# A change to a kernel

A Trainium2 kernel in raw Bass. Each change is traced through the code before it is run; then its result is given, and at the end why.

## The inputs

From the reference program:

~~~python
D_MODEL = 2048
BATCH = 1
SEQ = 256
DEPTH = 2
HEAD_DIM = 128
N_HEADS = D_MODEL // HEAD_DIM
N_SB_HEADS = N_HEADS // 2
N_FOX_HEADS = N_HEADS - N_SB_HEADS
Q_BLOCK = 128
POOL_WINDOWS = (2, 4, 8, 16)
N_POOL_GROUPS = len(POOL_WINDOWS)
POOL_GROUP = D_MODEL // N_POOL_GROUPS
D_FF = ((int(8 * D_MODEL / 3) + 255) // 256) * 256
CONV_WIDTH = 3
N_MOD = 6
EPS = 1e-6
N_ATTN_LAYERS = (DEPTH + 1) // 2
N_POOL_LAYERS = DEPTH // 2
kernel_name = "stickbreak_fox_pool_convffn_adaln"
_drawn_inputs = setup_inputs
def setup_inputs(seed: int = 0) -> dict:
    key = jax.random.key(seed)
    ks = jax.random.split(key, 16)
    n = jax.random.normal
    D, F2 = D_MODEL, 2 * D_FF
    return {
        "x": n(ks[0], (BATCH, SEQ, D), jnp.float32),
        "c": n(ks[1], (BATCH, D), jnp.float32),
        "w_mod": n(ks[2], (DEPTH, D, N_MOD * D), jnp.float32) * (0.5 * D ** -0.5),
        "b_mod": n(ks[3], (DEPTH, N_MOD * D), jnp.float32) * 0.02,
        "norm_gain": 1.0 + 0.1 * n(ks[4], (DEPTH, 2, D), jnp.float32),
        "w_attn_in": n(ks[5], (N_ATTN_LAYERS, D, 3 * D + N_FOX_HEADS), jnp.float32) * D ** -0.5,
        "b_forget": jax.random.uniform(ks[6], (N_ATTN_LAYERS, N_FOX_HEADS), jnp.float32, 1.0, 4.0),
        "w_attn_out": n(ks[7], (N_ATTN_LAYERS, D, D), jnp.float32) * D ** -0.5,
        "w_pool": n(ks[8], (N_POOL_LAYERS, N_POOL_GROUPS, POOL_GROUP, POOL_GROUP), jnp.float32) * POOL_GROUP ** -0.5,
        "pool_scale": 1.0 + 0.1 * n(ks[9], (N_POOL_LAYERS, D), jnp.float32),
        "w_up": n(ks[10], (DEPTH, D, F2), jnp.float32) * D ** -0.5,
        "conv_w": n(ks[11], (DEPTH, CONV_WIDTH, F2), jnp.float32) * CONV_WIDTH ** -0.5,
        "conv_b": n(ks[12], (DEPTH, F2), jnp.float32) * 0.02,
        "w_down": n(ks[13], (DEPTH, D_FF, D), jnp.float32) * D_FF ** -0.5,
        "final_gain": 1.0 + 0.1 * n(ks[14], (D,), jnp.float32),
    }
def setup_inputs(seed=0):
    import zlib
    import numpy as np
    out = dict(_drawn_inputs(seed))
    spreads = {}
    factors = {'conv_b': 7.199}
    for name, (base, spread) in spreads.items():
        noise = np.random.default_rng([zlib.crc32(name.encode()), seed]).standard_normal(out[name].shape)
        drawn = base * np.exp(spread * noise) if base else spread * noise
        out[name] = __import__('jax').numpy.asarray(drawn.astype(out[name].dtype))
    for name, factor in factors.items():
        out[name] = (out[name] * factor).astype(out[name].dtype)
    return out
~~~

## The kernel

This version passes the check below. Parts that the changes do not touch are left out, as marked.

~~~python
from contextlib import ExitStack
import concourse.bass as bass
from concourse import mybir
ALU = mybir.AluOpType
ACT = mybir.ActivationFunctionType
F32 = mybir.dt.float32
F32R = mybir.dt.float32r
AX_X = mybir.AxisListType.X
P = 128
NEG = -1.0e30
EPS = 1e-6
ds = bass.ds
def decoder_trunk(nc, x, c, w_mod, b_mod, norm_gain, w_attn_in, b_forget, w_attn_out, w_pool,
                  pool_scale, w_up, conv_w, conv_b, w_down, final_gain, out):
    _, SEQ, D = x.shape
# ... lines 16 to 18 left out
    NF = b_forget.shape[1]
    HD = 128
    QT = SEQ // P
    KT = D // P
    FT = FF // P
    FT2 = 2 * FT
    assert SEQ == 256 and D == 2048 and LAYERS == 2 and NF == 8 and FT == 44
    SCALE = float(HD) ** -0.5
    NH = D // HD
    NSB = NH - NF
    UNIT_K, UNIT_N = 4, 512
    Q_QKV, Q_OUT, Q_UP, Q_DOWN = 12, 4, 2 * FT // 4, FT // 4
    QUAD_OUT = Q_QKV
    QUAD_FFN = [Q_QKV + Q_OUT, Q_QKV + Q_OUT + Q_UP + Q_DOWN + 1]
# ... lines 33 to 38 stand in the diff
    G_POOL = G_FFN[1] - 4
    CHUNKS = w_mod.shape[2] // 512
    SH1, SC1, G1, SH2, SC2, G2 = [16 * n for n in range(6)]
    with ExitStack() as ctx:
        def sb(name, shape, dt=F32):
            return ctx.enter_context(nc.sbuf_tensor(name, shape, dt))
        def sem(name):
            return ctx.enter_context(nc.semaphore(name))
        x_tok = sb("x_tok", [P, QT, D])
        h_hi = sb("h_hi", [P, KT, SEQ], F32R)
        h_lo = sb("h_lo", [P, KT, SEQ], F32R)
        g_hi = sb("g_hi", [P, 16, SEQ], F32R)
        g_lo = sb("g_lo", [P, 16, SEQ], F32R)
        raw = sb("raw", [P, 4, UNIT_K * UNIT_N])
        w_hi = sb("w_hi", [P, 4, 2, UNIT_N], F32R)
        w_lo = sb("w_lo", [P, 4, 2, UNIT_N], F32R)
        mraw = sb("mraw", [P, 4, 2, 512])
        macc = sb("macc", [P, 2, 2, 512])
        prm = sb("prm", [P, 11 * P])
        mods = sb("mods", [P, LAYERS * 96])
        amul = sb("amul", [P, 2 * LAYERS, KT])
        gps = sb("gps", [P, KT])
        cond = sb("cond", [P, KT])
        ssq = sb("ssq", [P, 2 * LAYERS + 1, QT, 4])
        nrm = sb("nrm", [P, 2 * LAYERS + 1, 4, QT])
        scrap = sb("scrap", [P, 1])
        ident = sb("ident", [P, P])
        ones = sb("ones", [P, P])
        negones = sb("negones", [P, P])
        negtri = sb("negtri", [P, P])
        tri = sb("tri", [P, P])
        keep = sb("keep", [P, 384])
        drop = sb("drop", [P, 384])
        dropf = sb("dropf", [P, 384])
# ... lines 73 to 80 stand in the diff
        Fq = sb("Fq", [P, NF, QT])
        fst = sb("fst", [P, 5, NF, QT])
        ps = ctx.enter_context(nc.psum_tensor("ps", [P, 8, 512], F32))
        xnT = work[:, 0:4096].rearrange("p (k t) -> p k t", k=KT)
        xn_first = raw[:, 2:4, :]
# ... lines 86 to 88 left out
        vv = work[:, 2048:3072].rearrange("p (a n) -> p a n", a=QT)
# ... lines 90 to 92 left out
        zs = work[:, 0:2048].rearrange("p (b a n) -> p b a n", b=2, a=QT)
        xn = work[:, 0:2048].rearrange("p (s a n) -> p s a n", s=2, a=QT)
        tmpn = work[:, 2048:3072].rearrange("p (t n) -> p t n", t=4)
        junk = work[:, 2048:3072].rearrange("p (a n) -> p a n", a=QT)
        gated = work[:, 3072:4096].rearrange("p (a n) -> p a n", a=QT)
# ... lines 98 to 120 left out
        def bank_tile(g2, t):
            return ps[:, 2 * g2 + t // 2, (t % 2) * 256:(t % 2) * 256 + 256]
# ... lines 123 to 129 left out
        s_x = sem("x_landed")
        s_wf = sem("wf_landed")
        raw_landed = [sem(f"raw_landed{n}") for n in range(4)]
# ... lines 133 to 137 left out
        prm_ready = sem("prm_ready")
        x_t = sem("x_transposed")
        x_copied = sem("x_copied")
        cond_s = sem("cond_silu")
        hi_ready = sem("hi_ready")
        lo_ready = sem("lo_ready")
        sub_used = sem("sub_used")
# ... lines 145 to 147 left out
        mod_acc = sem("mod_acc")
# ... lines 149 to 158 left out
        gate_fill = sem("gate_fill")
        gate_ready = sem("gate_ready")
        ms_ready = sem("ms_ready")
        rt_ready = sem("rt_ready")
# ... lines 163 to 170 stand in the diff
        z_done = sem("z_done")
        sb_act = sem("sb_act")
        l_ready = sem("l_ready")
        sp_ready = sem("sp_ready")
# ... lines 175 to 196 left out
        for hg in range(4):
# ... lines 198 to 211 left out
        for pos in sorted(SCHED):
# ... lines 213 to 222 left out
        def qkv_unit(pos):
            hg, j = divmod(pos, 12)
            return (hg, "kqv"[j % 3], j // 3) if hg == 0 else (hg, "kqv"[j // 4], j % 4)
        def qkv_slot(g):
            return 2 if g == 2 else g % 2
# ... lines 228 to 233 left out
        def first_chunk(s):
            return 4 * (s % 2) + s // 2
# ... lines 236 to 241 left out
        for pos in range(POS0, 64):
            for ch, j in mod_at(pos):
                if j == 7:
                    MOD_SUM[next(at for at in (pos + 2, pos + 1, *range(pos + 3, 64)) if at not in MOD_SUM and
                                 not any(k == "o" and n not in (13, 15) for k, n in SCHED.get(at, [])))] = ch
# ... lines 247 to 253 left out
        C_POOL = C_MASKS + sum(1 + (2 << gr) - 1 + 4 + 2 for gr in range(4))
        block = ctx.enter_context(nc.Block())
        @block.sync
        def _(sp):
# ... lines 258 to 263 stand in the diff
                         norm_gain.rearrange("l a (r p) -> (l a r) p", p=P)).then_inc(s_prm, 16)
            for l in range(LAYERS):
                sp.dma_start(prow[0:96, (1 + l) * P:(2 + l) * P], rows(b_mod[l])).then_inc(s_prm, 16)
# ... lines 267 to 286 stand in the diff
            for n, (cg, ks) in enumerate(OUT_UNITS):
                load(QUAD_OUT + n // 4, n % 4,
                     w_attn_out[0, 512 * ks:512 * ks + 512, 512 * cg:512 * cg + 512])
            for l in range(LAYERS):
# ... lines 291 to 294 left out
                for g0, n in BLOCKS:
                    with sp.Fori(0, n) as i:
                        for half in range(2):
                            for ks in range(4):
                                load(q + 2 * i + half, ks,
                                     w_up[l, 512 * ks:512 * ks + 512, ds(half * FF + 512 * g0 + 512 * i, 512)])
                    q += 2 * n
                    if n == 4:
                        with sp.Fori(0, 4) as i:
# ... lines 304 to 313 left out
            for b in range(8):
                k0, a = 4 * (b // 2), b % 2
                sp.wait_ge(y_ready, b + 1)
                sp.dma_start(out[0, a * P:(a + 1) * P, k0 * P:(k0 + 4) * P],
                             o_tok[:, a, k0 * P:(k0 + 4) * P]).then_inc(s_out, 16)
            sp.wait_ge(s_out, 16 * 8)
        @block.gpsimd
        def _(pool):
# ... lines 322 to 332 left out
            def early_piece(c_all, c_l, j):
# ... lines 334 to 338 left out
                else:
                    pool.wait_ge(mod_acc, 14 * c_all + 2 * j - 14)
                land(0, c_l, j, mod_slot(2, j), extra_landed[j - 5] if j >= 5 else mod_landed[j])
            def piece(l, c_all, c_l, j):
                if j < 4:
                    if not (isinstance(c_all, int) and c_all == 0):
                        pool.wait_ge(mod_acc, 14 * c_all + 2 * j - 6)
                elif j == 4:
                    pool.wait_ge(mod_first, 2 * c_all + 2)
                else:
                    pool.wait_ge(mod_acc, 14 * c_all + 2 * j - 8)
# ... lines 350 to 382 left out
            for gr in range(4):
# ... lines 384 to 391 left out
                for c0 in (0, 256):
                    pool.wait_ge(consts, steps[0])
                    const(pool.tensor_tensor(pmat[:, gr, c0:c0 + P], pmat[:, gr, c0:c0 + P], ident[:, :],
                                             ALU.subtract))
            assert steps[0] == C_POOL
            pieces(1, 0, CHUNKS)
        @block.tensor
# ... lines 399 to 405 stand in the diff
                        o = bank_tile(g2, t)
                        wh, wl = (w[:, s, kk, t * P:(t + 1) * P] for w in (w_hi, w_lo))
                        ah, al = act_hi[:, k + kk, :], act_lo[:, k + kk, :]
                        st = first and kk == 0 and t % 2 == 0
                        mm(o, wh, ah, start=st, stop=False, skip_group_check=True)
                        mm(o, wh, al, start=False, stop=False, skip_group_check=True)
                        i = mm(o, wl, ah, start=False, stop=last_half and kk == 1, skip_group_check=True)
                i.then_inc(sub_used, 1)
            def unit(q, j, k0, first, last, act_hi, act_lo, g2, h_need=None):
                for h in range(2):
                    if h_need is not None:
                        pe.wait_ge(hlo_ready, h_need + k0 + 2 * h + 2)
                    sub(q, j, h, k0 + 2 * h, last and h == 1, first and h == 0, act_hi, act_lo, g2)
            def unit_tok(q, j, k0, first, last, act_hi, act_lo, g2, h_need=None):
# ... lines 420 to 426 stand in the diff
                        for a in range(QT):
                            o = ps[:, 2 * g2 + a, :]
                            ah, al = (w[:, k, a * P:(a + 1) * P] for w in (act_hi, act_lo))
                            st = first and h == 0 and kk == 0
                            sp_ = last and h == 1 and kk == 1
                            mm(o, ah, w_hi[:, s, kk, :], start=st, stop=False)
# ... lines 433 to 438 stand in the diff
            def mod_sum(c_all, a, o_written):
                pe.wait_ge(mod_added, c_all + 1)
                if not (isinstance(c_all, int) and c_all == 0):
                    pe.wait_ge(mod_ready, c_all)
                if o_written:
                    pe.wait_ge(o_lo, o_written)
                for t in range(4):
                    i = mm(ps[:, 7, 256 + t:257 + t], macc[:, a, 0, t * P:(t + 1) * P], ones[:, 0:1],
                           start=True, stop=True)
                i.then_inc(mod_red, 1)
            def gate_rows(nth, col):
                for cg, bank in enumerate(GATE_BANKS[nth]):
                    if bank in GATE_BANKS[nth][:cg]:
                        pe.wait_ge(gate_ready, 4 * nth + 1)
                    for t in range(4):
                        i = mm(ps[:, bank, t * P:(t + 1) * P], col(4 * cg + t).to_broadcast([P, P]), ident[:, :],
                               start=True, stop=True)
                    i.then_inc(gate_fill, 1)
            def transposes(n):
                for c in range(4):
                    pe.wait_ge(xn_dve, 4 * n + c - 3)
                    pe.wait_ge(xn_act, 4 * n + c - 3)
                    for p in range(2):
# ... lines 462 to 472 left out
                        i.then_inc(x_t, 1)
            pe.wait_ge(consts, C_IDENT)
            pe.wait_ge(s_c, 16)
            nc.tensor.transpose(ps[:, 7, 0:KT], prow[0:KT, 0:P], ident[0:KT, 0:KT]).then_inc(c_t, 1)
# ... lines 477 to 483 left out
            for b in range(8):
                if b >= 4:
                    pe.wait_ge(x_copied, b - 3)
# ... lines 487 to 491 left out
                i.then_inc(x_t, 1)
            pe.wait_ge(prm_ready, 3)
# ... lines 494 to 515 left out
            def suffix_sums(n):
# ... lines 517 to 521 left out
                mm(z[:, 256:384], negtri[:, :], spn[:, 256:384], start=False, stop=True,
                   skip_group_check=True).then_inc(cum_done, 1)
# ... lines 524 to 531 left out
            def head_out(n, mods_written):
# ... lines 533 to 539 left out
                elif n:
                    pe.wait_ge(o_lo, n)
                pe.wait_ge(mod_ready, mods_written)
                pe.wait_ge(bank1_free, 3 * (n // 4) + 3)
                w = weights_buf(n)
                v0, v1 = (vv[:, a, (n % 4) * HD:(n % 4 + 1) * HD] for a in range(QT))
                mm(out_bank(n), v0, w[:, 0:256], start=True, stop=False)
# ... lines 547 to 562 stand in the diff
                pe.wait_ge(f_dve, 2)
                mm(ps[:, 6, 0:NF], tri[:, :], nls[:, 0, :], start=True, stop=True)
                mm(ps[:, 6, NF:2 * NF], ones[:, :], nls[:, 0, :], start=True, stop=False)
                mm(ps[:, 6, NF:2 * NF], tri[:, :], nls[:, 1, :], start=False, stop=True).then_inc(f_done, 1)
            def attention_steps(pos):
# ... lines 568 to 571 left out
                for kind, n in SCHED.get(pos, []):
                    if kind == "z":
                        scores(n)
                    elif kind == "c":
                        (suffix_sums if n < NSB else flip_probs)(n)
                    else:
                        head_out(n, MODS[pos])
                if mod_sum_at(pos) is not None:
                    ch = mod_sum_at(pos)
                    mod_sum(ch, (ch + 1) % 2, o_before(pos))
# ... lines 582 to 606 stand in the diff
                pos = 48 + n
                if n == 6:
                    pe.wait_ge(mod_ready, 12)
                    pe.wait_ge(att_free, len(ALLOC))
# ... lines 611 to 613 left out
                if ks == 0:
                    group_slot_free(G_OUT + cg)
                pe.wait_ge(o_lo, 4 * (ks + 1))
                unit_tok(QUAD_OUT + n // 4, n % 4, 4 * ks, ks == 0, ks == 3, g_hi, g_lo, cg % 2)
# ... lines 618 to 622 left out
            def mlp(l):
# ... lines 624 to 626 left out
                for g0, n in BLOCKS:
                    last_block = n == 3
                    with_mod = l == 0 or g0 == 0
                    with pe.Fori(0, n) as i:
                        for half in range(2):
                            group_slot_free(g + 2 * i + half)
                            pe.wait_ge(t_ready, KT * nm + 4 * half + 4)
                            for ks in range(4):
                                unit(q + 2 * i + half, ks, 4 * ks, ks == 0, ks == 3, h_hi, h_lo, half,
                                     h_need=KT * nm)
                        if with_mod:
                            pe.wait_ge(t_ready, KT * nm + KT)
# ... lines 639 to 646 left out
                    if not last_block:
                        with pe.Fori(0, 2) as i:
                            for half in range(2):
                                group_slot_free(g + 2 * i + half)
                                for ks in range(4):
                                    if l == 0 and half == 1 and ks == 0:
                                        mod_sum(2 * i + ch, 1, NH)
                                    pe.wait_ge(glo_ready, 2 * (gi + g0 + ks + 1))
# ... lines 655 to 661 left out
                    else:
                        for cg in range(4):
                            group_slot_free(g + cg)
                            for ks in range(3):
# ... lines 666 to 668 left out
                                pe.wait_ge(glo_ready, 2 * (gi + g0 + ks + 1))
# ... lines 670 to 672 left out
            pe.wait_ge(t_ready, 2 * KT)
# ... lines 674 to 677 left out
            def pool_project(gr):
                group_slot_free(G_POOL + gr)
                if gr < 2:
                    pe.wait_ge(t_ready, 2 * KT + 4 * gr + 4)
                unit_tok(QUAD_POOL, gr, 4 * gr, True, True, h_hi, h_lo, gr % 2, h_need=2 * KT)
            def pool_tokens(gr):
                pe.wait_ge(bank0_free, G_POOL + gr + 1)
                pe.wait_ge(bank1_free, G_POOL + gr + 1)
                pe.wait_ge(t_ready, 3 * KT)
# ... lines 687 to 691 left out
                mm(pool_bank(gr, 1), pmat[:, gr, 2 * P:3 * P], z1, start=False, stop=True).then_inc(pool_y, 1)
# ... lines 693 to 706 left out
        @block.scalar
        def _(act):
            def A(o, i, f, **kw):
                return nc.scalar.activation(o, i, f, **kw)
# ... lines 711 to 717 stand in the diff
                      ACT.Copy).then_inc(hi_ready, 1)
            def first_products(c_all, a, red):
                act.wait_ge(*mod_landing(c_all, 0))
                if red is not None:
                    act.wait_ge(mod_red, red)
                for kk in range(2):
                    A(macc[:, a, kk, :], mraw[:, 0, kk, :], ACT.Copy,
                      scale=cond[:, kk:kk + 1]).then_inc(mod_first, 1)
            def squares(n, cg):
                for a in range(QT):
                    if n == 0:
                        act.wait_ge(s_x, 16)
                    else:
                        act.wait_ge(x_done, XD[n] + 2 * cg + a + 1)
                        act.wait_ge(sq_ready, 8 * n + 2 * cg + a - 1)
                    A(raw[:, 2 + a, 512 * cg:512 * cg + 512] if n == 0 else junk[:, a, :],
                      x_tok[:, a, 512 * cg:512 * cg + 512], ACT.Square,
                      accum_out=ssq[:, n, a, cg:cg + 1]).then_inc(sq_ready, 1)
            def root(n):
                act.wait_ge(ms_ready, n + 1)
                A(nrm[:, n, 2, :], nrm[:, n, 1, :], ACT.Sqrt).then_inc(rt_ready, 1)
            def sqrt_table():
                A(scrap[:, :], ones[:, 0:1], ACT.Sqrt)
            def gate_copy(nth, cg):
                row = grow_out if nth == 0 else grow_mlp
                act.wait_ge(gate_fill, 4 * nth + cg + 1)
                A(row[:, 512 * cg:512 * cg + 512], ps[:, GATE_BANKS[nth][cg], :], ACT.Copy).then_inc(gate_ready, 1)
            def normalized(n):
                act.wait_ge(rn_ready, n + 1)
                for c in range(4):
                    if c >= 2:
                        act.wait_ge(x_t, 8 * n + 2 * c - 2)
                    A(xn[:, c % 2, 1, :], x_tok[:, 1, 512 * c:512 * c + 512], ACT.Copy,
                      scale=nrm[:, n, 3, 1:2]).then_inc(xn_act, 1)
            def modulate(n, tiles=range(KT)):
                for t in tiles:
                    act.wait_ge(t_ready, n * KT + t + 1)
                    A(h_hi[:, t, :], tmpn[:, t % 4, :] if n else xnT[:, t, :], ACT.Copy).then_inc(hhi_ready, 1)
            act.wait_ge(c_t, 1)
# ... lines 757 to 762 stand in the diff
                    i = A(prm[:, k * P:k * P + ROWS[k]], ps[:, 4 + b, (k - n0) * P:(k - n0) * P + ROWS[k]],
# ... lines 764 to 786 stand in the diff
                if n >= 2:
                    act.wait_ge(sp_ready, n - 1)
                A(L, z, ACT.Abs).then_inc(sb_act, 1)
                act.wait_ge(sb_act, 2 * n + 1)
                A(L, L, ACT.Exp, scale=-1.0).then_inc(sb_act, 1)
                act.wait_ge(sb_act, 2 * n + 2)
                A(L, L, ACT.Ln, bias=1.0).then_inc(l_ready, 1)
            def softmax_exp(n):
                f = n - NSB
                act.wait_ge(bias_ready, f + 1)
                for a, (lo, hi) in enumerate(((0, P), (P, 384))):
                    A(att[:, f % 4, lo:hi], att[:, f % 4, lo:hi], ACT.Exp, bias=fst[:, 2, f, a:a + 1],
# ... lines 799 to 806 left out
            def stick_weights(n):
                act.wait_ge(att_free, ALLOC[("z", n)] + 1)
                A(weights_buf(n), weights_buf(n), ACT.Exp).then_inc(w_ready, 1)
            def head_hi(n):
                act.wait_ge(o_done, n + 1)
                A(g_hi[:, n, :], out_bank(n), ACT.Copy).then_inc(o_hi, 1)
            def attention_steps(pos):
                if pos == 11:
                    act.wait_ge(f_dve, 1)
                    A(fg[:, 1], fg[:, 0], ACT.Abs).then_inc(f_act, 1)
                    act.wait_ge(f_act, 1)
                    A(fg[:, 2], fg[:, 1], ACT.Exp, scale=-1.0).then_inc(f_act, 1)
                    act.wait_ge(f_act, 2)
                    A(fg[:, 3], fg[:, 2], ACT.Ln, bias=1.0).then_inc(f_act, 1)
                for kind, n in SCHED.get(pos, []):
                    if kind == "z":
                        (softplus_tail if n < NSB else softmax_exp)(n)
                    elif kind == "c" and n < NSB:
                        stick_weights(n)
                    elif kind == "o":
                        head_hi(n)
                for kind, n in SCHED.get(pos, []):
                    if kind == "z" and n >= NSB:
                        softmax_scale(n)
            for pos in range(POS0, 64):
                attention_steps(pos)
                if pos == 54:
                    for cg in range(4):
                        gate_copy(0, cg)
                    act.wait_ge(consts, C_ONES)
                    sqrt_table()
# ... lines 838 to 850 stand in the diff
                        else:
                            act.wait_ge(z_done, 4 * hg)
                    for b, bank_free in enumerate((bank0_free, bank1_free)):
                        A(dst[:, 512 * b:512 * b + 512], ps[:, 2 * qkv_slot(g) + b, :], ACT.Copy,
                          scale=SCALE if kind == "q" else 1.0).then_inc(bank_free, 1)
                n = pos - 48
                if n in (6, 7, 11):
                    squares(1, {6: 0, 7: 1, 11: 2}[n])
            split(16, 1)
            def boundary(n, gates):
# ... lines 861 to 863 left out
                squares(n, 3)
# ... lines 865 to 871 left out
            def conv_last_tap(l, used, dst, first_tile, slot, need):
                act.wait_ge(sub_used, used)
                act.wait_ge(gg_ready, need)
                for t in range(4):
                    A(dst[:, t, :], bank_tile(slot, t), ACT.Identity,
                      scale=prm[:, ds(first_tile + CWcol(l, 2) + t, 1)],
                      bias=prm[:, ds(first_tile + CBcol(l) + t, 1)]).then_inc(conv_act, 1)
            def mlp(l):
                q, g, gi = QUAD_FFN[l], G_FFN[l], 11 * l
                ch = 24 if l == 0 else 44
                for g0, n in BLOCKS:
                    with_mod = l == 0 or g0 == 0
                    with act.Fori(0, n) as i:
# ... lines 885 to 894 left out
                        for b in range(2):
                            act.wait_ge((bank0_free, bank1_free)[b], g + 2 * i + 2)
                            A(yg[:, 2 * b:2 * b + 2, :], yg[:, 2 * b:2 * b + 2, :], ACT.Silu).then_inc(silu_done, 1)
                        for b in range(2):
                            act.wait_ge(gg_ready, 2 * i + (2 * (gi + g0) + b + 2))
                            A(g_hi[:, ds(4 * i + 2 * b, 2), :], yg[:, 2 * b:2 * b + 2, :],
                              ACT.Copy).then_inc(ghi_ready, 1)
# ... lines 902 to 933 left out
            for u in range(4):
                split(QUAD_POOL + (u + 2) // 4, (u + 2) % 4)
                act.wait_ge(sub_used, 8 * QUAD_POOL + 2 * u + 2)
                if u >= 2:
                    act.wait_ge(pool_y, u - 1)
                A(zs[:, u % 2, 0, :], ps[:, 2 * (u % 2), :], ACT.Copy).then_inc(bank0_free, 1)
            for cg in range(3):
                squares(3, cg)
            boundary(3, None)
            mlp(1)
            squares(4, 3)
            root(4)
        @block.vector
        def _(dve):
            V = nc.vector
            steps = [0]
            def step(ins):
                ins.then_inc(dve_step, 1)
                steps[0] += 1
# ... lines 953 to 960 stand in the diff
                                    raw[:, j % 4, h * 1024:(h + 1) * 1024].rearrange("p (k n) -> p k n", k=2),
                                    w_hi[:, s, :, :].bitcast(F32), ALU.subtract).then_inc(lo_ready, 1)
            def piece(c_all, j, a):
                if j:
                    dve.wait_ge(*mod_landing(c_all, j))
                    for kk in range(2):
                        k = 2 * j + kk
                        if j == 1:
                            dve.wait_ge(mod_first, 2 * c_all + kk + 1)
                        else:
                            dve.wait_ge(mod_acc, 14 * c_all + k - 3)
                        V.scalar_tensor_tensor(macc[:, a, kk, :], mod_slot(c_all, j)[:, kk, :], cond[:, k:k + 1],
                                               macc[:, a, kk, :], ALU.mult, ALU.add).then_inc(mod_acc, 1)
                if j == 7:
                    dve.wait_ge(mod_acc, 14 * c_all + 14)
                    V.tensor_tensor(macc[:, a, 0, :], macc[:, a, 0, :], macc[:, a, 1, :],
                                    ALU.add).then_inc(mod_added, 1)
            def mod_bias(c_all, l, c_l):
                dve.wait_ge(mod_red, c_all + 1)
                V.tensor_tensor(mods[:, ds(4 * c_l + 96 * l, 4)], ps[:, 7, 256:260],
                                prm[:, ds(P * (1 + l) + 4 * c_l, 4)], ALU.add).then_inc(mod_ready, 1)
            def norm_stats(n):
                dve.wait_ge(sq_ready, 8 * n + 8)
                step(V.reduce_sum(nrm[:, n, 0, :], ssq[:, n, :, :], AX_X))
                V.tensor_scalar(nrm[:, n, 1, :], nrm[:, n, 0, :], 1.0 / D, EPS, ALU.mult, ALU.add).then_inc(ms_ready, 1)
            def norm_rstd(n):
                dve.wait_ge(rt_ready, n + 1)
                V.reciprocal(nrm[:, n, 3, :], nrm[:, n, 2, :]).then_inc(rn_ready, 1)
                dve.wait_ge(rn_ready, n + 1)
            def norm_gain_vec(n, k0=0, k1=KT):
                l, m = n // 2, n % 2
                dve.wait_ge(mod_ready, k1 // 2 if n == 0 else 24 * l + (20 if m else 8))
                sc = 96 * l + (SC2 if m else SC1)
                step(V.tensor_scalar(amul[:, n, k0:k1], mods[:, sc + k0:sc + k1], 1.0, None, ALU.add))
                step(V.tensor_tensor(amul[:, n, k0:k1], amul[:, n, k0:k1],
                                     prm[:, GAIN + KT * n + k0:GAIN + KT * n + k1], ALU.mult))
            def normalized(n):
                for c in range(4):
                    if c >= 2:
                        dve.wait_ge(x_t, 8 * n + 2 * c - 2)
# ... lines 1001 to 1004 left out
            def scaled(n, t):
                if n == 0:
                    dve.wait_ge(x_copied, t // 2 + 1)
                    src, dst = xnT[:, t, :], xnT[:, t, :]
                else:
                    dve.wait_ge(x_t, 8 * n + t // 2 + 1)
                    src, dst = ps[:, t // 2, (t % 2) * 256:(t % 2) * 256 + 256], tmpn[:, t % 4, :]
                    if t >= 4:
                        dve.wait_ge(hhi_ready, n * KT + t - 3)
                        dve.wait_ge(hlo_ready, n * KT + t - 3)
                V.tensor_scalar(dst, src, amul[:, n, t:t + 1], mods[:, shift_at(n) + t:shift_at(n) + t + 1],
                                ALU.mult, ALU.add).then_inc(t_ready, 1)
            def h_rest(n, t):
                dve.wait_ge(t_ready, n * KT + t + 1)
                dve.wait_ge(hhi_ready, n * KT + t + 1)
                V.tensor_tensor(h_lo[:, t, :], tmpn[:, t % 4, :] if n else xnT[:, t, :],
                                h_hi[:, t, :].bitcast(F32), ALU.subtract).then_inc(hlo_ready, 1)
            def modulate(n, k0=0):
                for t in range(k0, KT + 2):
                    if t < KT:
                        scaled(n, t)
                    if t >= k0 + 2:
                        h_rest(n, t - 2)
            def residual(g, used, slot, row, col, gates, before):
                dve.wait_ge(sub_used, used)
# ... lines 1030 to 1032 left out
                for a in range(QT):
                    V.tensor_tensor(gated[:, a, :], ps[:, 2 * slot + a, :], row[:, ds(col, 512)],
                                    ALU.mult).then_inc((bank0_free, bank1_free)[a], 1)
                for a in range(QT):
# ... lines 1037 to 1080 stand in the diff
                if n >= 2:
                    dve.wait_ge(cum_done, n - 1)
                step(V.scalar_tensor_tensor(spn, att_bank(("z", n)), 0.0, att[:, n % 2, :], ALU.max, ALU.add))
                V.tensor_tensor(spn, spn, keep[:, :], ALU.mult).then_inc(sp_ready, 1)
            def stick_exponent(n):
# ... lines 1086 to 1088 left out
                V.scalar_tensor_tensor(weights_buf(n), att_bank(("z", n)), 0.0, drop[:, :],
                                       ALU.min, ALU.add).then_inc(att_free, 1)
            def softmax_bias(n):
# ... lines 1092 to 1098 left out
                V.tensor_tensor(pb, att_bank(("z", n)), dropf[:, :], ALU.add).then_inc(att_free, 1)
# ... lines 1100 to 1103 left out
                V.tensor_tensor(fst[:, 2, f, :], Fq[:, f, :], fst[:, 1, f, :],
                                ALU.subtract).then_inc(bias_ready, 1)
            def softmax_rsum(n):
                f = n - NSB
                dve.wait_ge(p_exp, 2 * f + 2)
                V.reciprocal(fst[:, 4, f, :], fst[:, 3, f, :]).then_inc(rsum_ready, 1)
            def take_flipped(n):
                dve.wait_ge(cum_done, n + 1)
                dve.wait_ge(o_done, max(n - 3, NSB))
                V.tensor_copy(weights_buf(n), att_bank(("c", n))).then_inc(att_free, 1)
            def head_lo(n):
                dve.wait_ge(o_hi, n + 1)
                V.tensor_tensor(g_lo[:, n, :], out_bank(n), g_hi[:, n, :].bitcast(F32),
                                ALU.subtract).then_inc(o_lo, 1)
            def attention_steps(pos):
                if pos == 10:
                    dve.wait_ge(f_done, 1)
                    dve.wait_ge(s_wf, 32)
# ... lines 1122 to 1138 left out
                for kind, n in todo:
                    if kind == "z" and n < NSB:
                        stick_softplus(n)
                    elif kind == "z":
                        softmax_bias(n)
                for kind, n in todo:
                    if kind == "c" and n >= NSB:
                        take_flipped(n)
                for kind, n in todo:
                    if kind == "z" and n >= NSB:
                        softmax_rsum(n)
                    elif kind == "o":
                        head_lo(n)
            dve.wait_ge(consts, C_MASKS)
            for pos in range(POS0, 64):
                if pos == 14:
                    dve.wait_ge(f_dve, 3)
                attention_steps(pos)
                if mod_sum_at(pos) is not None:
# ... lines 1158 to 1164 stand in the diff
                    norm_gain_vec(1)
                if n in (6, 7, 11, 15):
                    cg = {6: 0, 7: 1, 11: 2, 15: 3}[n]
                    residual(G_OUT + cg, 2 * (pos + 1), cg % 2, grow_out, 512 * cg, cg + 1, 2 * cg if cg else None)
            split(16, 1)
            def conv_taps(l, dst, first_tile, slot, c0):
                for b in range(2):
                    dve.wait_ge(conv_act, c0 + 2 * b + 2)
                    for tap, sh in ((1, 1), (0, 2)):
                        for t in (2 * b, 2 * b + 1):
                            if tap == 0:
                                dve.wait_ge(conv_tap, c0 + t + 1)
                            i = V.scalar_tensor_tensor(
                                dst[:, t, sh:SEQ], bank_tile(slot, t)[:, 0:SEQ - sh],
# ... lines 1179 to 1183 left out
            def mlp(l):
# ... lines 1185 to 1187 left out
                for g0, n in BLOCKS:
                    with_mod = l == 0 or g0 == 0
                    last_block = n == 3
                    with dve.Fori(0, n) as i:
# ... lines 1192 to 1207 left out
                        for b in range(2):
                            dve.wait_ge(ghi_ready, 2 * i + (2 * (gi + g0) + b + 1))
                            V.tensor_tensor(g_lo[:, ds(4 * i + 2 * b, 2), :], yg[:, 2 * b:2 * b + 2, :],
                                            g_hi[:, ds(4 * i + 2 * b, 2), :].bitcast(F32),
                                            ALU.subtract).then_inc(glo_ready, 1)
# ... lines 1213 to 1280 left out
            for u in range(4):
                split(QUAD_POOL + (u + 2) // 4, (u + 2) % 4)
                dve.wait_ge(sub_used, 8 * QUAD_POOL + 2 * u + 2)
                if u >= 2:
                    dve.wait_ge(pool_y, u - 1)
                V.tensor_copy(zs[:, u % 2, 1, :], ps[:, 2 * (u % 2) + 1, :]).then_inc(bank1_free, 1)
# ... lines 1287 to 1293 left out
            for b in range(8):
# ... lines 1295 to 1297 left out
                V.scalar_tensor_tensor(o_tok[:, a, 512 * cg:512 * cg + 512], x_tok[:, a, 512 * cg:512 * cg + 512],
                                       nrm[:, 4, 3, a:a + 1], ps[:, 4 + cg, :], ALU.mult, ALU.mult).then_inc(y_ready, 1)
# ... lines 1300 to 1317 left out
~~~

## The check

Each version is built for the chip and then run in the instruction-level simulator with its race detector on. The run must end, and the outputs must be finite and agree with the reference within bounds. A version can fail by a data race, a semaphore race, a deadlock, NaN or inf, wrong values, a read of memory that it has not written, or a refusal by the build. The simulator fills memory that was never written with NaN and refuses most reads of bytes that still belong to an earlier tile.

## Change 1, to the kernel above

~~~diff
--- before.py
+++ after.py
@@ -33,6 +33,8 @@
     QUAD_POOL = QUAD_FFN[1] - 1
     QUADS = QUAD_FFN[1] + Q_UP + Q_DOWN
     UNITS = 4 * QUADS
+    RAW = 12
+    H0 = 2 * RAW
     BLOCKS = [(0, 4), (4, 4), (8, 3)]
     G_OUT = Q_QKV
     G_FFN = [G_OUT + 4, G_OUT + 4 + 2 * 11 + 12 + 4]
@@ -73,8 +75,6 @@
         pmat = sb("pmat", [P, 4, 384])
         work = sb("work", [P, 6144])
         wf = sb("wf", [P, KT, NF])
-        wf_hi = sb("wf_hi", [P, KT, NF], F32R)
-        wf_lo = sb("wf_lo", [P, KT, NF], F32R)
         bfb = sb("bfb", [P, NF])
         fg = sb("fg", [P, 4, QT, NF])
         nls = sb("nls", [P, QT, NF])
@@ -163,8 +163,6 @@
         t_ready = sem("t_ready")
         hhi_ready = sem("hhi_ready")
         hlo_ready = sem("hlo_ready")
-        wf_split = sem("wf_split")
-        wf_hi_s = sem("wf_hi")
         f_done = sem("f_done")
         f_act = sem("f_act")
         f_dve = sem("f_dve")
@@ -258,6 +256,7 @@
             def rows(v):
                 return v.rearrange("(r p) -> r p", p=P)
             sp.dma_start(prow[0:KT, 0:P], rows(c[0])).then_inc(s_c, 16)
+            sp.dma_start(x_tok[:, :, :], x[0].rearrange("(a p) n -> p a n", p=P)).then_inc(s_x, 16)
             sp.dma_start(prow[PSC:PSC + KT, 0:P], rows(pool_scale[0])).then_inc(s_prm, 16)
             sp.dma_start(prow[FGAIN:FGAIN + KT, 0:P], rows(final_gain)).then_inc(s_prm, 16)
             sp.dma_start(prow[GAIN:GAIN + 64, 0:P],
@@ -267,20 +266,23 @@
                 for i in range(3):
                     sp.dma_start(prow[0:FT2, CWcol(l, i):CWcol(l, i) + P], rows(conv_w[l, i])).then_inc(s_prm, 16)
                 sp.dma_start(prow[0:FT2, CBcol(l):CBcol(l) + P], rows(conv_b[l])).then_inc(s_prm, 16)
-            sp.dma_start(x_tok[:, :, :], x[0].rearrange("(a p) n -> p a n", p=P)).then_inc(s_x, 16)
-            with nc.allow_non_contiguous_dma("the eight forget columns, the bias on every partition"):
-                sp.dma_start(wf[:, :, :], w_attn_in[0, :, 3 * D:3 * D + NF]
-                             .rearrange("(k p) n -> p k n", p=P)).then_inc(s_wf, 16)
-                sp.dma_start(bfb[:, :], b_forget[0:1, :].to_broadcast([P, NF])).then_inc(s_wf, 16)
-            sp.wait_ge(mod_acc, 26)
             def load(q, j, src):
-                if not (isinstance(q, int) and q == 0):
-                    sp.wait_ge(lo_ready, 8 * q + 2 * j - 6)
-                elif j >= 2:
-                    sp.wait_ge(x_t, 8)
+                if isinstance(q, int) and q == 0:
+                    sp.wait_ge(mod_acc, (18, 24, 26, 26)[j])
+                    if j >= 2:
+                        sp.wait_ge(x_t, 8)
+                elif isinstance(q, int) and 4 * q + j < RAW + 4:
+                    sp.wait_ge(sub_used, 8 * q + 2 * j - 6)
+                else:
+                    sp.wait_ge(lo_ready, 8 * q + 2 * j - 6 - H0)
                 sp.dma_start(raw[:, j % 4, :].rearrange("p (k n) -> p k n", k=UNIT_K),
                              src.rearrange("(k p) n -> p k n", p=P)).then_inc(raw_landed[j % 4], 16)
             for pos in range(48):
+                if pos == 4:
+                    with nc.allow_non_contiguous_dma("the eight forget columns, the bias on every partition"):
+                        sp.dma_start(wf[:, :, :], w_attn_in[0, :, 3 * D:3 * D + NF]
+                                     .rearrange("(k p) n -> p k n", p=P)).then_inc(s_wf, 16)
+                        sp.dma_start(bfb[:, :], b_forget[0:1, :].to_broadcast([P, NF])).then_inc(s_wf, 16)
                 hg, kind, ks = qkv_unit(pos)
                 col = {"q": 0, "k": D, "v": 2 * D}[kind] + 512 * hg
                 load(pos // 4, pos % 4, w_attn_in[0, 512 * ks:512 * ks + 512, col:col + 512])
@@ -399,7 +401,7 @@
         def _(pe):
             mm = nc.tensor.matmul
             def sub(q, j, h, k, last_half, first, act_hi, act_lo, g2):
-                pe.wait_ge(lo_ready, 8 * q + 2 * j + h + 1)
+                pe.wait_ge(lo_ready, 8 * q + 2 * j + h + 1 - H0)
                 s = (2 * j + h) % 4
                 for kk in range(2):
                     for t in range(4):
@@ -420,7 +422,7 @@
                 for h in range(2):
                     if h_need is not None:
                         pe.wait_ge(hlo_ready, h_need + k0 + 2 * h + 2)
-                    pe.wait_ge(lo_ready, 8 * q + 2 * j + h + 1)
+                    pe.wait_ge(lo_ready, 8 * q + 2 * j + h + 1 - H0)
                     s = (2 * j + h) % 4
                     for kk in range(2):
                         k = k0 + 2 * h + kk
@@ -433,6 +435,24 @@
                             mm(o, ah, w_lo[:, s, kk, :], start=False, stop=False)
                             i = mm(o, al, w_hi[:, s, kk, :], start=False, stop=sp_)
                     i.then_inc(sub_used, 1)
+            def unit_raw(pos):
+                hg, kind, ks = qkv_unit(pos)
+                slot, j = "kqv".index(kind), pos % 4
+                pe.wait_ge(raw_landed[j], 16 * (pos // 4 + 1))
+                for kk in range(UNIT_K):
+                    k = 4 * ks + kk
+                    pe.wait_ge(t_ready, k + 1)
+                    st, sp_ = ks == 0 and kk == 0, ks == 3 and kk == 3
+                    w = raw[:, j, UNIT_N * kk:UNIT_N * kk + UNIT_N]
+                    if kind == "v":
+                        for a in range(QT):
+                            i = mm(ps[:, 2 * slot + a, :], xnT[:, k, a * P:(a + 1) * P], w, start=st, stop=sp_)
+                    else:
+                        for t in range(4):
+                            i = mm(bank_tile(slot, t), w[:, t * P:(t + 1) * P], xnT[:, k, :],
+                                   start=st and t % 2 == 0, stop=sp_, skip_group_check=True)
+                    if kk % 2:
+                        i.then_inc(sub_used, 1)
             def group_slot_free(g):
                 pe.wait_ge(bank0_free, g - 1)
                 pe.wait_ge(bank1_free, g - 1)
@@ -547,16 +567,11 @@
                 mm(out_bank(n)[:, P:256], v1, w[:, 256:384], start=False, stop=True).then_inc(o_done, 1)
             def forget_logits(cq):
                 if cq == 0:
-                    pe.wait_ge(wf_split, 1)
-                    pe.wait_ge(ms_ready, 1)
-                pe.wait_ge(hlo_ready, 4 * cq + 4)
+                    pe.wait_ge(s_wf, 32)
                 for a in range(QT):
                     for k in range(4 * cq, 4 * cq + 4):
-                        ah, al = (w[:, k, a * P:(a + 1) * P] for w in (h_hi, h_lo))
-                        o = ps[:, 6, a * NF:(a + 1) * NF]
-                        mm(o, ah, wf_hi[:, k, :], start=(k == 0 and a == 0), stop=False, skip_group_check=True)
-                        mm(o, ah, wf_lo[:, k, :], start=False, stop=False, skip_group_check=True)
-                        i = mm(o, al, wf_hi[:, k, :], start=False, stop=(k == KT - 1), skip_group_check=True)
+                        i = mm(ps[:, 6, a * NF:(a + 1) * NF], xnT[:, k, a * P:(a + 1) * P], wf[:, k, :],
+                               start=(k == 0 and a == 0), stop=(k == KT - 1), skip_group_check=True)
                 if cq == 3:
                     i.then_inc(f_done, 1)
             def forget_sums():
@@ -582,25 +597,27 @@
             def qkv_product(pos):
                 hg, kind, ks = qkv_unit(pos)
                 g = 3 * hg + "kqv".index(kind)
-                if ks == 0 and g >= 3:
+                if ks == 0:
                     group_slot_free(g)
                 if kind == "v":
                     unit_tok(pos // 4, pos % 4, 4 * ks, ks == 0, ks == 3, h_hi, h_lo, qkv_slot(g))
                 else:
-                    unit(pos // 4, pos % 4, 4 * ks, ks == 0, ks == 3, h_hi, h_lo, qkv_slot(g),
-                         h_need=0 if hg == 0 else None)
+                    unit(pos // 4, pos % 4, 4 * ks, ks == 0, ks == 3, h_hi, h_lo, qkv_slot(g))
             mod_sum(1, 0, 0)
+            pe.wait_ge(x_copied, 8)
             for pos in range(POS0):
-                qkv_product(pos)
-                if pos % 3 == 0:
-                    forget_logits(pos // 3)
+                unit_raw(pos)
                 if pos % 3 == 1:
                     mod_sum(2 * (pos // 3) + 2, 1, 0)
+                if pos % 3 == 2:
+                    forget_logits(pos // 3)
                     mod_sum(2 * (pos // 3) + 3, 0, 0)
             pe.wait_ge(consts, C_MASKS)
             for pos in range(POS0, 48):
+                if pos == RAW:
+                    pe.wait_ge(hlo_ready, KT)
                 attention_steps(pos)
-                qkv_product(pos)
+                (unit_raw if pos < RAW else qkv_product)(pos)
                 if pos == 9:
                     forget_logits(3)
             for n, (cg, ks) in enumerate(OUT_UNITS):
@@ -711,7 +728,7 @@
             def split(q, j):
                 act.wait_ge(raw_landed[j % 4], 16 * (q + j // 4 + 1))
                 for h in range(2):
-                    if not (isinstance(q, int) and 8 * q + 2 * j + h < 4):
+                    if not (isinstance(q, int) and 8 * q + 2 * j + h < H0 + 4):
                         act.wait_ge(sub_used, 8 * q + 2 * j + h - 3)
                     A(w_hi[:, (2 * j + h) % 4, :, :],
                       raw[:, j % 4, h * 1024:(h + 1) * 1024].rearrange("p (k n) -> p k n", k=2),
@@ -757,6 +774,9 @@
             A(cond[:, :], ps[:, 7, 0:KT], ACT.Silu).then_inc(cond_s, 1)
             act.wait_ge(cond_s, 1)
             first_products(0, 1, None)
+            for cg in range(4):
+                squares(0, cg)
+            root(0)
             for b, (n0, n1) in enumerate(((0, 4), (4, 8), (8, 11))):
                 act.wait_ge(prm_t, b + 1)
                 for k in range(n0, n1):
@@ -764,23 +784,16 @@
                           ACT.Copy)
                 i.then_inc(prm_ready, 1)
             first_products(1, 0, None)
-            for cg in range(4):
-                squares(0, cg)
-            root(0)
             for b in range(8):
                 act.wait_ge(x_t, b + 1)
                 A(xnT[:, 2 * b:2 * b + 2, :].rearrange("p a n -> p (a n)"), ps[:, b % 4, :],
                   ACT.Copy).then_inc(x_copied, 1)
-            act.wait_ge(s_wf, 32)
-            A(wf_hi[:, :, :], wf[:, :, :], ACT.Copy).then_inc(wf_hi_s, 1)
             for cq in range(4):
                 if cq < 3:
                     first_products(2 * cq + 2, 1, 2 * cq + 1)
                 modulate(0, range(4 * cq, 4 * cq + 4))
-                for n in range(3 if cq < 3 else 2):
-                    if n == 2:
-                        first_products(2 * cq + 3, 0, 2 * cq + 2)
-                    split((3 * cq + n) // 4, (3 * cq + n) % 4)
+                if cq < 3:
+                    first_products(2 * cq + 3, 0, 2 * cq + 2)
             def softplus_tail(n):
                 z, L = att_bank(("z", n)), att[:, n % 2, :]
                 act.wait_ge(z_done, n + 1)
@@ -838,13 +851,15 @@
                 for ch, j in mod_at(pos):
                     if j == 0:
                         first_products(ch, (ch + 1) % 2, ch - 1)
-                if pos < 63:
+                if RAW <= pos + 2 < 65:
                     split((pos + 2) // 4, (pos + 2) % 4)
                 g = qkv_done(pos)
                 if g is not None:
                     hg, kind, _ks = qkv_unit(pos)
                     dst = {"k": kT, "q": qT, "v": vv}[kind].rearrange("p a b -> p (a b)")
                     act.wait_ge(sub_used, 2 * pos + 2)
+                    if pos == 9:
+                        act.wait_ge(hlo_ready, 12)
                     if hg:
                         if kind == "v":
                             act.wait_ge(o_done, 4 * hg)
@@ -953,8 +968,8 @@
                 dve.wait_ge(dve_step, steps[0])
             def split(q, j, halves=(0, 1)):
                 for h in halves:
-                    dve.wait_ge(hi_ready, 8 * q + 2 * j + h + 1)
-                    if not (isinstance(q, int) and 8 * q + 2 * j + h < 4):
+                    dve.wait_ge(hi_ready, 8 * q + 2 * j + h + 1 - H0)
+                    if not (isinstance(q, int) and 8 * q + 2 * j + h < H0 + 4):
                         dve.wait_ge(sub_used, 8 * q + 2 * j + h - 3)
                     s = (2 * j + h) % 4
                     V.tensor_tensor(w_lo[:, s, :, :],
@@ -1037,44 +1052,32 @@
                     dve.wait_ge((bank0_free, bank1_free)[a], g + 1)
                     V.tensor_tensor(x_tok[:, a, ds(col, 512)], x_tok[:, a, ds(col, 512)], gated[:, a, :],
                                     ALU.add).then_inc(x_done, 1)
-            HALF_AT = (5, 6, 7, 8, 12, 13)
             dve.wait_ge(cond_s, 1)
             for ch in range(8):
                 for j in range(8):
                     piece(ch, j, (ch + 1) % 2)
-                    if ch == 1 and j == 1:
+                    if ch == 0 and j == 6:
                         norm_stats(0)
-                    if ch == 1 and j == 3:
+                    if ch == 0 and j == 7:
                         norm_rstd(0)
                         for a in range(QT):
                             V.tensor_scalar(xn_first[:, a, :], x_tok[:, a, :], nrm[:, 0, 3, a:a + 1], None,
                                             ALU.mult).then_inc(xn0_ready, 1)
-                    if ch == 1 and j == 6:
-                        dve.wait_ge(prm_ready, 3)
-                        mod_bias(0, 0, first_chunk(0))
-                    if ch >= 2 and ch % 2 == 0 and j == 2 or ch >= 3 and ch % 2 and j == 6:
+                    if ch % 2 and j == 4:
+                        if ch == 1:
+                            dve.wait_ge(prm_ready, 3)
                         mod_bias(ch - 1, 0, first_chunk(ch - 1))
-                    if ch == 2 and j == 0:
-                        dve.wait_ge(wf_hi_s, 1)
-                        V.tensor_tensor(wf_lo[:, :, :], wf[:, :, :], wf_hi[:, :, :].bitcast(F32),
-                                        ALU.subtract).then_inc(wf_split, 1)
-                    if ch < 2:
-                        continue
-                    cq, at = ch // 2 - 1, 8 * (ch % 2) + j
-                    if at == 2:
-                        norm_gain_vec(0, 4 * cq, 4 * cq + 4)
-                    if 2 <= at < 6:
-                        scaled(0, 4 * cq + at - 2)
-                    if 3 <= at < 7:
-                        h_rest(0, 4 * cq + at - 3)
-                    if at in HALF_AT:
-                        pos, h = 3 * cq + HALF_AT.index(at) // 2, HALF_AT.index(at) % 2
-                        split(pos // 4, pos % 4, (h,))
-            mod_bias(7, 0, first_chunk(7))
-            norm_gain_vec(0, 12, 16)
-            modulate(0, 12)
-            split(2, 1)
-            split(2, 2)
+                if ch % 2:
+                    cq = ch // 2
+                    if cq:
+                        for t in range(4 * cq - 4, 4 * cq):
+                            h_rest(0, t)
+                    mod_bias(ch, 0, first_chunk(ch))
+                    norm_gain_vec(0, 4 * cq, 4 * cq + 4)
+                    for t in range(4 * cq, 4 * cq + 4):
+                        scaled(0, t)
+            for t in range(12, KT):
+                h_rest(0, t)
             def stick_softplus(n):
                 spn = att[:, 2 + n % 2, :]
                 dve.wait_ge(l_ready, n + 1)
@@ -1158,7 +1161,7 @@
                     mod_bias(mod_sum_at(pos), 0, mod_sum_at(pos))
                 for ch, j in mod_at(pos):
                     piece(ch, j, (ch + 1) % 2)
-                if pos < 63:
+                if RAW <= pos + 2 < 65:
                     split((pos + 2) // 4, (pos + 2) % 4)
                 n = pos - 48
                 if n == 14:
~~~

### Trace

1. The diff in order.
- RAW=12 and H0=24 are added.
- wf_hi, wf_lo and the semaphores wf_split and wf_hi are removed.
- The x_tok load moves first. The wf/bfb loads move to pos 4 of the sync loop, and `load` gets three regimes.
- Waits on hi_ready and lo_ready lose H0.
- `unit_raw` multiplies fp32 raw by fp32 xnT for pos 0..11. `forget_logits` uses xnT and wf.
- ACT runs squares/root earlier, has no splits before pos 12, and gains a hlo_ready wait at pos 9.
- The DVE preamble is reordered, and its splits also start at pos 12.

2. Raw slots for the first twelve units. Load pos 4 waits `sub_used` 8+0-6 = 2. `unit_raw` increments at kk=1 and kk=3, so 2 means pos 0 has finished with raw[0]. Pos 12 waits 18, which is pos 8 done; pos 15 waits 24, which is pos 11 done. Pos 16 has 4q+j = 16, so it waits lo_ready 32-6-24 = 2, both halves of pos 12. The PE's own wait, `16 * (pos // 4 + 1)`, is met only by its load, since the next load on that slot follows consumption. No ambiguous count.

3. Splits. ACT at pos 10 evaluates RAW<=12 and splits pos 12. Indices 24..27 pass without a sub_used wait and fill w slots 0..3 for the first time. Index 28 (pos 14) waits sub_used 25, the first half of pos 12, whose slot 0 it reuses. DVE waits hi_ready 1 for the first half and PE waits lo_ready 1. The upper bound pos+2<65 equals pos<63. The conv waits on sub_used stay valid because each raw unit still adds 2.

4. PSUM for `unit_raw`. Slots 0,1,2 are banks 0..5. Banks 0..3 were transpose targets, and `pe.wait_ge(x_copied, 8)` covers ACT's reads. Banks 4..6 held the parameter transposes; ACT copies these before x_copied, and PE waits prm_ready 3. For k/q, start falls on t=0 and t=2 at ks=kk=0, each clearing one bank; t=1 and t=3 find clear bits and overwrite, as the Trainium skill's PSUM page says. For v each a has a full bank and 512 columns. At pos 12, g=3 uses slot 1 and waits for both free counts to reach 2, the k and q copies.

5. Operands. raw, xnT and wf are all F32 in SBUF; `mod_sum` already multiplies F32 by F32. Unit free sizes are 512 or 256, K is 128. The weight slice `512*kk` with t*P is the same k/n layout that the load writes. Forget logits use 8 columns, start only at k=0,a=0, with a=1 overwriting cleared bits.

6. Can the preamble deadlock? ACT: first_products(0), squares, root(0), which waits ms_ready. DVE produces that after piece (0,6), which needs only chunk 0 landings and mod_first 2. norm_rstd follows root. ACT then copies prm and does first_products(1). PE prm transposes belong to the omitted lines before the x transposes; nothing printed ties them to DVE.
- Chunk 1, j=4: mod_bias(0) needs mod_red 1, after the x transposes and prm_ready. x_copied needs only chunk 1's first landing. End of chunk 1: PE mod_sum(1) needs mod_added 2 and mod_ready 1, both given. norm_gain_vec waits mod_ready 2; chunks 0 and 4 are shift and scale for tiles 0..3. t_ready reaches 4.
- Chunk 3, j=4: mod_bias(2) needs PE past pos 1: raw[1] and t_ready 4. The end of chunk 3 needs PE past pos 2 and forget_logits(0), hence s_wf 32. That load sits at sync pos 4, before that position's sub_used wait and after loads 0..3, which need mod_acc 26 and x_t 8. These occur in chunk 1. h_rest 0..3 needs hhi 4, given by ACT before first_products(3).
- Chunk 7: PE units 6,7,8 need t_ready 12, available after chunk 5. first_products(7) needs mod_red 6, given by mod_sum(5) after pos 5. Tiles 12..15 then scale, ACT copies them, DVE h_rest finishes. No cycle.

7. macc reuse. first_products(ch) waits mod_red ch-1, so the sum of ch-2 has been read. Bank 7: mod_sum(ch) waits mod_ready ch, so DVE has read the previous four columns. Sound.

8. xnT now lives longer. `vv` is work[2048:3072], tiles 8..11. Its copy comes after pos 11's sub_used 24, with all earlier PE reads complete since matmuls complete in order. kT and qT definitions are left out; if they fill 0:2048, PE's readers of tiles 0..7 are pos 0..5 and forget_logits 0 and 1, before pos 9. The DVE h_rest reads were once covered through PE's h_need; the new `hlo_ready, 12` at pos 9 covers tiles 0..11.

9. Tiles 12..15, work[3072:4096], are read by PE at pos 9, 10, 11 and forget_logits(3). `gated` is written only from pos 54. `att` has no printed allocation and may be a view of work. Could ACT's Abs into att come before unit_raw(11) ends? Only if scores(0) is scheduled at pos 11. SCHED is omitted; `act.wait_ge(z_done, 4 * hg)` at pos 15 fits scores from pos 12 on, which follow unit 11. Not shown to fail.

10. raw[0] and raw[1] at q=0. The waits drop from 26 to 18 and 24, chunk 1 through j=2 and j=5. mod_slot is omitted, so the last reader cannot be read off. For raw[2:4], xn_first is covered by x_t 8. Squares write raw[2:4] earlier than before; DVE's xn_first write follows sq_ready 8.

11. h_hi/h_lo: first PE use is pos 12, after `hlo_ready, KT`, and each h_rest waited for hhi. DVE's bias read of bfb keeps `s_wf, 32`. Other readers of the removed wf_split are all removed in the diff.

12. Weighing: counts, start flags and preamble ordering close. The riskiest access is the long-lived xnT under kT/qT/vv; sub_used plus `hlo_ready, 12` closes the printed part. The residual risk is a race through the unseen mod_slot or att views. The forecast is a pass.

Verdict before the run: it passes the check (chance of passing: 77 in 100).

### Result

The version passed the check. It also gave the right result on a Trainium2 chip.

## Why change 1 passed

A near version failed with a data race:

~~~text
PsumBankConflict: PSUM bank conflict (core 0): PE WRITE(ps) and the earlier Activation READ(ps) both use PSUM bank 0, partitions 0-31, and nothing orders them: the earlier instruction is Activation instruction #30 and engine PE is only synchronized with Activation instructions through #29.
Prior Instruction I-9259 : ACT Activation wait:S[x_transposed]>=5 out=[dt.float32@work_set+2048:[[6144, 128], [1, 512]]] in=[dt.float32@ps_set:[[4096, 128], [1, 512]], 0, 1, 0] func=ActivationFunctionType.Copy  update:S[x_copied]++1
[cut]
~~~

From that version to this one:

~~~diff
--- before.py
+++ after.py
@@ -605,4 +605,5 @@
                     unit(pos // 4, pos % 4, 4 * ks, ks == 0, ks == 3, h_hi, h_lo, qkv_slot(g))
             mod_sum(1, 0, 0)
+            pe.wait_ge(x_copied, 8)
             for pos in range(POS0):
                 unit_raw(pos)
~~~

The easiest place to break is PE's first write into banks 0 to 3 after the x transposes. ACT's last four copies, b = 4 to 7, still read those banks. The old first product waited for `hlo_ready` 2. `h_rest` raises that only after `hhi_ready`, which ACT raises after all eight copies in its program order, so the old kernel was protected through the split of h.

`unit_raw` waits only for its raw landing and `t_ready, k + 1`. For k = 0 that is 1, and `scaled(0, 0)` needs only `x_copied` 1. The transposes add x_copied 7 - 3 = 4, so PE knows of copies b = 0 to 3 only. `mod_sum(1, 0, 0)` adds nothing later: its chain passes through `first_products(1, 0, None)`, which ACT issues before the copies.

The near version's message fits exactly. The ACT copy waits `x_transposed` >= 5 and writes work at 2048, so it is b = 4, tile 8, bank 0. It is instruction #30, while PE is synchronized through #29, copy b = 3. The PE write is likely the first matmul of `unit_raw(0)`, since the message does not name it.

`pe.wait_ge(x_copied, 8)` closes this. The rule is the PSUM page's: two engines on one bank and quadrant need ordering, reads included.

The trace in hindsight. The forecast was right. Step 4 decided it: it quotes `pe.wait_ge(x_copied, 8)` as the cover for ACT's reads of banks 0 to 3, which is the line the near version lacks. One detail is false: step 1 says that the x_tok load moves first, while the diff puts it second, after the load of `c`; nothing in the forecast rests on it.

Step 12 ranked the lifetime of xnT as the riskiest access and left the bank handover unranked; the near run shows the handover was a real hazard.

Steps 8, 9 and 10 rested on left-out lines: the kT and qT views, the place of att, SCHED and `mod_slot`. Step 9's placing of the scores from pos 12 on was a guess. The pass shows that the simulator found no race at any of them, but not the printed reason why. The chip gave the right result, which by itself does not prove ordering.

To carry over. When a product stops reading a derived buffer and waits on an earlier semaphore instead, list what the old wait also ordered, especially another engine's last reads of the PSUM banks that the product overwrites.
